# A change to a kernel

A Trainium2 kernel in Tile for eight cores. Each change is traced through the code before it is run; then its result is given, and at the end why.

## The inputs

From the reference program:

~~~python
D_MODEL = 2048
BATCH = 1
SEQ = 512
DEPTH = 1
DEC_BATCH = 1
DEC_SEQ = 256
PAST_LEN = 128
ATTN_HEADS = 16
ATTN_HEAD_DIM = 128
ATTN_WIDTH = ATTN_HEADS * ATTN_HEAD_DIM
DILATED_PATTERNS = ((128, 1), (512, 4), (2048, 16))
N_BUCKETS = 32
BUCKET_MAX_DIST = 1024
SSM_HEADS = 32
SSM_HEAD_DIM = 64
SSM_WIDTH = SSM_HEADS * SSM_HEAD_DIM
SSM_GROUPS = 4
SSM_HEADS_PER_GROUP = SSM_HEADS // SSM_GROUPS
SSM_STATE = 128
CONV_WIDTH = 5
CHUNK = 128
CONV_CH = SSM_WIDTH + 2 * SSM_GROUPS * SSM_STATE
MIX_WIDTH = ATTN_WIDTH + SSM_WIDTH
IN_COLS = 4 * ATTN_WIDTH + SSM_WIDTH + CONV_CH + 2 * SSM_HEADS
EPS = 1e-6
kernel_name = "hybrid_dilated_attn_ssd_encoder"
_drawn_inputs = setup_float32
def setup_float32(seed: int = 0) -> dict:
    key = jax.random.key(0)
    ks = jax.random.split(key, 16)
    f32 = jnp.float32
    dt0 = jnp.exp(jax.random.uniform(ks[8], (DEPTH, SSM_HEADS), f32) * (math.log(0.1) - math.log(0.001))
                  + math.log(0.001))
    dt1 = jnp.exp(jax.random.uniform(ks[9], (DEPTH, SSM_HEADS), f32) * (math.log(0.1) - math.log(0.001))
                  + math.log(0.001))
    return {
        "x_prompt": jax.random.normal(ks[0], (BATCH, SEQ, D_MODEL), f32),
        "x_sample": jax.random.normal(ks[1], (DEC_BATCH, DEC_SEQ, D_MODEL), f32),
        "pre_norm_g": 1.0 + 0.1 * jax.random.normal(ks[2], (DEPTH, D_MODEL), f32),
        "w_in": jax.random.normal(ks[3], (DEPTH, D_MODEL, IN_COLS), f32) * D_MODEL ** -0.5,
        "rel_bias_table": 0.5 * jax.random.normal(ks[4], (N_BUCKETS, ATTN_HEADS), f32),
        "attn_norm_g": 1.0 + 0.1 * jax.random.normal(ks[5], (DEPTH, ATTN_WIDTH), f32),
        "conv_w": jax.random.normal(ks[6], (DEPTH, CONV_WIDTH, CONV_CH), f32) * CONV_WIDTH ** -0.5,
        "conv_b": 0.02 * jax.random.normal(ks[7], (DEPTH, CONV_CH), f32),
        "dt_bias_fwd": dt0 + jnp.log(-jnp.expm1(-dt0)),
        "dt_bias_bwd": dt1 + jnp.log(-jnp.expm1(-dt1)),
        "a_log_fwd": jnp.log(jax.random.uniform(ks[10], (DEPTH, SSM_HEADS), f32, 1.0, 16.0)),
        "a_log_bwd": jnp.log(jax.random.uniform(ks[11], (DEPTH, SSM_HEADS), f32, 1.0, 16.0)),
        "d_skip": 1.0 + 0.1 * jax.random.normal(ks[12], (DEPTH, SSM_HEADS), f32),
        "ssm_norm_g": 1.0 + 0.1 * jax.random.normal(ks[13], (DEPTH, SSM_WIDTH), f32),
        "w_out": jax.random.normal(ks[14], (DEPTH, MIX_WIDTH, D_MODEL), f32) * MIX_WIDTH ** -0.5,
        "post_norm_g": 1.0 + 0.1 * jax.random.normal(ks[15], (DEPTH, D_MODEL), f32),
    }
def setup_float32(seed=0):
    import zlib
    import numpy as np
    out = dict(_drawn_inputs(seed))
    spreads = {}
    factors = {'conv_b': 2.956}
    for name, (base, spread) in spreads.items():
        noise = np.random.default_rng([zlib.crc32(name.encode()), seed]).standard_normal(out[name].shape)
        drawn = base * np.exp(spread * noise) if base else spread * noise
        out[name] = __import__('jax').numpy.asarray(drawn.astype(out[name].dtype))
    for name, factor in factors.items():
        out[name] = (out[name] * factor).astype(out[name].dtype)
    return out
def setup_inputs():
    return {k: jnp.asarray(v).astype(jnp.bfloat16) for k, v in setup_float32(0).items()}
~~~

## The kernel

This version passes the check below. Parts that the changes do not touch are left out, as marked.

~~~python
import contextlib
import math
import numpy as np
import ml_dtypes
import concourse.bass as bass
from concourse import mybir
BF = mybir.dt.bfloat16
F32 = mybir.dt.float32
AF = mybir.ActivationFunctionType
OP = mybir.AluOpType
AX = mybir.AxisListType
G8 = [list(range(8))]
EPS = 1e-6
C8 = ("core_a", "core_b", "hbm")
def input_shard_spec():
    return {
        "rel_bias_table": (None, C8),
        "attn_norm_g": (None, C8),
        "dt_bias_fwd": (None, C8),
        "dt_bias_bwd": (None, C8),
        "a_log_fwd": (None, C8),
        "a_log_bwd": (None, C8),
# ... lines 23 to 27 left out
def _bucket(rel):
    nb, max_exact = 16, 8
    n = np.abs(rel)
    nf = np.maximum(n, 1).astype(np.float32)
    large = max_exact + (
        np.log(nf / np.float32(max_exact)).astype(np.float32)
        / np.float32(math.log(1024 / max_exact)) * np.float32(nb - max_exact)
    ).astype(np.int32)
    large = np.minimum(large, nb - 1)
    return np.where(rel > 0, nb, 0) + np.where(n < max_exact, n, large)
# ... lines 38 to 54 left out
def kernel(tc, ins, outs):
    nc = tc.nc
    with tc.manual_schedule():
        _body(tc, nc, ins, outs)
def _body(tc, nc, ins, outs):
# ... lines 60 to 64 left out
    scr = nc.dram_tensor("bias_scr", [2, 128, 1024], F32)
    SC = 1.0 / math.sqrt(128.0)
# ... lines 67 to 70 left out
    with contextlib.ExitStack() as st:
# ... lines 72 to 74 left out
        pj = st.enter_context(tc.psum_pool(name="pj", bufs=3))
        ptr = st.enter_context(tc.psum_pool(name="ptr", bufs=2))
        pe_ = st.enter_context(tc.psum_pool(name="pe", bufs=2))
        py = st.enter_context(tc.psum_pool(name="py", bufs=1))
        wps_stack = contextlib.ExitStack()
        wps = wps_stack.enter_context(tc.sbuf_pool(name="ssmw", bufs=2))
        x96 = cp.tile([128, 2048], BF, name="x96", tag="b4a")[0:96, :]
        sync.dma_start(out=x96[0:64, :], in_=xp[0, bass.ds(pid * 64, 64), :])
        sync.dma_start(out=x96[64:96, :], in_=xs_in[0, bass.ds(pid * 32, 32), :])
        mats = cp.tile([128, 6, 128], BF, name="mats")
        ident = mats[:, 0, :]
        prow = cp.tile([16, 128], BF, name="prow")
        tabb = cp.tile([35, 2], BF, name="tabb")
        oneh = cp.tile([35, 1024], BF, name="oneh")
        act.dma_start(out=ident, in_=mats_d[:, 0, :])
        act.dma_start(out=prow[:], in_=ins["pre_norm_g"][0].rearrange("(k p) -> k p", p=128))
        warm = wps.tile([128, 512], BF, name="warm", bufs=1)
        dve.memset(warm[:], 0.0)
        wact = cp.tile([1, 2], F32, name="wact")
        dve.memset(wact[:], 0.0)
        act.activation(wact[:, 0:1], wact[:, 1:2], AF.Sqrt)
        w_bc = cp.tile([128, 16, 128], BF, name="w_bc")
        def w_tile(name):
            return cp.tile([128, 16, 264], BF, name=name, tag="w256", bufs=3)
        def load_w(name, off):
            t = w_tile(name)[:, :, 0:256]
            for h in range(2):
                sync.dma_start(out=t[:, h * 8:(h + 1) * 8, :], in_=wsrc[:, h * 8:(h + 1) * 8, bass.ds(off, 256)])
            return t
        bv = w_tile("bvt")[:].rearrange("p a b -> p (a b)")[:, 0:4096].bitcast(F32).rearrange("p (h c) -> p h c", h=2)
        w_xs = w_tile("w_xs")[:, :, 0:256]
        def load_bcxs(k0, k1):
            hs = slice(k0, k1)
            sync.dma_start(out=w_bc[:, hs, :], in_=wsrc[:, hs, bass.ds(pid * 128 + 12288, 128)])
            sync.dma_start(out=w_xs[:, hs, :], in_=wsrc[:, hs, bass.ds(pid * 256 + 10240, 256)])
        load_bcxs(0, 4)
        qrow = cp.tile([22, 128], BF, name="qrow")
        def load_rows():
            cw, cb = ins["conv_w"], ins["conv_b"]
            sync.dma_start(out=qrow[0:10, :], in_=cw[0, :, bass.ds(pid * 256, 256)])
            sync.dma_start(out=qrow[10:15, :], in_=cw[0, :, bass.ds(pid * 128 + 2048, 128)])
            sync.dma_start(out=qrow[15:17, :], in_=cb[:, bass.ds(pid * 256, 256)])
            sync.dma_start(out=qrow[17:18, :], in_=cb[:, bass.ds(pid * 128 + 2048, 128)])
            sync.dma_start(out=qrow[18:20, :], in_=ins["attn_norm_g"][0].rearrange("(k p) -> k p", p=128))
            sync.dma_start(out=qrow[20:22, :], in_=ins["ssm_norm_g"][0].rearrange("(k p) -> k p", p=128))
        mhalf = cp.tile([128, 25], F32, name="mhalf")
        pool.memset(mhalf[:, 0:24], -0.5)
        pool.memset(mhalf[:, 24:25], EPS)
        tz = wps.tile([128, 6, 256], BF, name="tz", bufs=1)
        u = [wps.tile([128, 776], BF, name=f"u{i}", bufs=1) for i in range(3)]
# ... lines 125 to 131 left out
        ones32 = cp.tile([96, 128], F32, name="ones32")
        pool.memset(ones32[:], 1.0)
        wps_ = py.tile([128, 512], F32, name="warmps", tag="y")
        def warm_pe(n, w=512):
            for _ in range(n):
                pe.matmul(wps_[:, 0:w], lhsT=warm[:, 128:256], rhs=warm[:, 0:w], start=True, stop=True)
        warm_pe(6)
        gpre = cp.tile([128, 16], BF, name="gpre")
        tpg = ptr.tile([128, 8, 128], BF, name="tp", tag="tp")
        pe.transpose(tpg[:, 0, 0:16], prow[:], ident[0:16, 0:16])
        dve.tensor_copy(out=gpre[:], in_=tpg[:, 0, 0:16])
        hloc = cp.tile([128, 16, 96], BF, name="hloc", tag="b3")
        CH = ((0, 2), (2, 2), (4, 4), (8, 4), (12, 4))
        hTp = [hp.tile([128, n, 8, 64], BF, name=f"hTp{c}", offset=k0 * 1536) for c, (k0, n) in enumerate(CH)]
        hTs = [hp.tile([128, n, 8, 32], BF, name=f"hTs{c}", offset=k0 * 1536 + n * 1024) for c, (k0, n) in enumerate(CH)]
        where = {k: (c, k - k0) for c, (k0, n) in enumerate(CH) for k in range(k0, k0 + n)}
        r_p = cp.tile([128, 8, 64], F32, name="r_p")
        r_s = cp.tile([128, 8, 32], F32, name="r_s")
        with tc.collective(replica_groups=G8, shared_outs=[t[:] for t in hTp + hTs], sems=len(CH)) as cc:
            incs = []
            for c, (k0, nk) in enumerate(CH):
                tp = ptr.tile([128, 8, 128], BF, name="tp", tag="tp")
                for k in range(nk):
                    pe.transpose(tp[:, k, 0:96], x96[:, (k0 + k) * 128:(k0 + k + 1) * 128], ident[0:96, 0:96])
                dve.tensor_tensor(out=hloc[:, k0:k0 + nk, :], in0=tp[:, 0:nk, 0:96],
                                  in1=gpre[:, k0:k0 + nk].unsqueeze(2).broadcast_to([128, nk, 96]), op=OP.mult)
                if c in (1, 2, 3):
                    k1 = CH[c + 1][0]
# ... lines 160 to 162 left out
                r = cc.sems[c]
                n = cc.remote_dma_broadcast_einops(hTp[c][:], hloc[:, k0:k0 + nk, 0:64], remote_sem=r, repeat="R p k t -> S p k R t")
                n += cc.remote_dma_broadcast_einops(hTs[c][:], hloc[:, k0:k0 + nk, 64:96], remote_sem=r, repeat="R p k t -> S p k R t")
                incs.append(n)
            load_rows()
            ss = cp.tile([96, 2], F32, name="ssx")
            for j in range(2):
                act.activation(tz[0:96, 0:4, :].rearrange("p a b -> p (a b)"), x96[:, j * 1024:j * 1024 + 1024], AF.Square, accum_out=ss[:, j:j + 1])
            rx = cp.tile([96, 2], F32, name="rx")
# ... lines 172 to 174 left out
            rdiag = cp.tile([96, 96], F32, name="rdiag")
            dve.tensor_scalar(out=rdiag[:], in0=ident[0:96, 0:96], scalar1=rx[:, 1:2], scalar2=None, op0=OP.mult)
            def bias_mm(h):
                for i in range(2):
                    psv = ptr.tile([128, 512], F32, name="psv", tag="tp")
                    pe.matmul(psv[:], lhsT=tabb[:, h:h + 1].broadcast_to([35, 128]), rhs=oneh[:, i * 512:(i + 1) * 512], start=True, stop=True)
                    act.copy(bv[:, h, i * 512:(i + 1) * 512], psv[:])
            bias_mm(0)
            warm_pe(9)
            act.activation(wact[:, 0:1], wact[:, 1:2], AF.Exp)
            r_loc = cp.tile([128, 96], F32, name="r_loc")
            def row_norms():
                psr = ptr.tile([128, 512], F32, name="psr", tag="tp")
                pe.matmul(psr[:, 0:96], lhsT=ones32[:], rhs=rdiag[:], start=True, stop=True)
                dve.tensor_copy(out=r_loc[:], in_=psr[:, 0:96])
# ... lines 190 to 197 left out
        def h_prompt(k):
            return hTp[where[k][0]][:, where[k][1]].rearrange("p r t -> p (r t)")
        def h_sample(k):
            return hTs[where[k][0]][:, where[k][1]].rearrange("p r t -> p (r t)")
        def h_tok(k, t):
            if t < 4:
                return h_prompt(k)[:, t * 128:(t + 1) * 128]
            return h_sample(k)[:, (t - 4) * 128:(t - 3) * 128]
        cwf = cp.tile([128, 18], F32, name="cwf")
        gatt = cp.tile([128, 4], F32, name="gatt")
        gssm = gatt[:, 2:4]
        pa = [pj.tile([128, 512], F32, name="pa", tag="pj") for _ in range(3)]
        pb = [pe_.tile([128, 512], F32, name="pbe", tag="e") for _ in range(2)] + [py.tile([128, 256], F32, name="pby", tag="y")]
        def cw(i, n):
            j = (17 if n == 5 else 10 + n) if i == 0 else 14 + i if n == 5 else 2 * n + i - 1
            return cwf[:, j:j + 1]
        def evac_u(i):
            for src, (o, n, r_) in zip((pa[i], pb[i]), rT):
                dve.tensor_tensor(out=u[i][:, o + 2 + 4 * (o > 0):o + 2 + 4 * (o > 0) + n], in0=src[:, 0:n], in1=r_, op=OP.mult)
        for c, (k0, nk) in enumerate(CH):
            for i, (w, j) in enumerate(((w_bc, 0), (w_xs, 0), (w_xs, 1))):
                for k in range(k0, k0 + nk):
                    l = w[:, k, j * 128:(j + 1) * 128]
                    pe.matmul(pa[i][:], lhsT=l, rhs=h_prompt(k), start=k == 0, stop=k == 15)
                    pe.matmul(pb[i][:, 0:256], lhsT=l, rhs=h_sample(k), start=k == 0, stop=k == 15)
                if c == 0 and i == 2:
                    bias_mm(1)
                    row_norms()
# ... lines 226 to 233 left out
                    dtb = cp.tile([128, 8], BF, name="dtb")
                    alog = cp.tile([128, 8], BF, name="alog")
                    dsk = cp.tile([128, 4], BF, name="dsk")
# ... lines 237 to 241 left out
                    TB = cp.tile([128, 2, 896], F32, name="TB")
                    for h in range(2):
                        sync.dma_start(out=TB[:, h, :], in_=bass.AP(scr, h * 128 * 1024 + 127, [[1023, 128], [1, 896]]))
                if c == 3 and i == 0:
                    tpq = ptr.tile([128, 8, 128], BF, name="tp", tag="tp")
# ... lines 247 to 249 left out
        rn = cp.tile([128, 2, 6], F32, name="rn")
        rj = cp.tile([128, 128], F32, name="rj", tag="b4a")
        for t in range(6):
            src = rT[0][2][:, t * 128:(t + 1) * 128] if t < 4 else rT[1][2][:, (t - 4) * 128:(t - 3) * 128]
            dve.scalar_tensor_tensor(out=rj[:], in0=src, scalar=1.0, in1=ident, op0=OP.mult, op1=OP.mult, accum_out=rn[:, 0, t:t + 1])
        dve.tensor_scalar(out=rn[:, 1, :], in0=rn[:, 0, :], scalar1=0.5, scalar2=None, op0=OP.mult)
        def conv_split(i, out):
            buf = cp.tile([128, 8, 768], BF, name="cbuf", tag="t12", bufs=2)[:].rearrange("p a b -> p (a b)").bitcast(F32)
            acc, prod = buf[:, 0:772], [buf[:, 772:1544], buf[:, 1544:2316]]
            act.activation(acc, u[i][:, 0:772], AF.Identity, scale=cw(i, 0), bias=cw(i, 5))
            yield
            for n in range(1, 5):
                p_ = prod[n % 2]
                act.activation(p_, u[i][:, n:n + 772], AF.Copy, scale=cw(i, n))
                pool.tensor_tensor(out=acc, in0=acc, in1=p_, op=OP.add)
                yield
            yield from conv_gate(acc, out)
        def conv_gate(acc, out):
            th = wps.tile([128, 772], F32, name="th", bufs=1)
            act.activation(th[:], acc, AF.Tanh)
            yield
            for o, a_, n in ((0, 0, 512), (512, 516, 256)):
                dve.scalar_tensor_tensor(out=out[:, o:o + n], in0=th[:, a_:a_ + n], scalar=1.0, in1=acc[:, a_:a_ + n],
                                         op0=OP.add, op1=OP.mult)
            yield
        def conv_steps(i, out):
            u_ = u[i]
            acc = wps.tile([128, 772], F32, name="acc", bufs=2)
            dve.tensor_scalar(out=acc[:], in0=u_[:, 0:772], scalar1=cw(i, 0), scalar2=cw(i, 5), op0=OP.mult, op1=OP.add)
            yield
            for n in range(1, 5):
                dve.scalar_tensor_tensor(out=acc[:], in0=u_[:, n:n + 772], scalar=cw(i, n), in1=acc[:], op0=OP.mult, op1=OP.add)
                yield
            yield from conv_gate(acc[:], out)
        def steps(gen, n):
            for _ in range(n):
                next(gen)
        dtr = cp.tile([128, 6, 8], F32, name="dtr")
        zg = cp.tile([128, 6, 256], BF, name="zg", tag="s1")
        def zs_tile(t):
            ps = pj.tile([128, 512], F32, name="pz", tag="pj")
            for k in range(16):
                pe.matmul(ps[:, 0:264], lhsT=h_tok(k, t), rhs=w_zs[:, k, :], start=k == 0, stop=k == 15)
            act.activation(tz[:, t, :], ps[:, 0:256], AF.Tanh, scale=rn[:, 1, t:t + 1])
            act.activation(zg[:, t, :], ps[:, 0:256], AF.Copy, scale=rn[:, 1, t:t + 1])
            act.activation(dtr[:, t, :], ps[:, 256:264], AF.Copy, scale=rn[:, 0, t:t + 1])
        bc_loc = wps.tile([128, 768], BF, name="bc_loc", bufs=1)
        xsT = [wps.tile([128, 768], BF, name=f"xsT{j}", bufs=1) for j in range(2)]
        c0, c1, c2 = conv_steps(0, bc_loc), conv_steps(1, xsT[0]), conv_split(2, xsT[1])
        bc_all = cp.tile([128, 8, 768], BF, name="bc_all", tag="t12", bufs=2)
        evac_u(0)
        steps(c0, 1)
        evac_u(2)
        steps(c2, 3)
        zs_tile(0)
        steps(c0, 1)
        evac_u(1)
        for _ in range(3):
            steps(c1, 1)
            steps(c0, 1)
        steps(c2, 1)
        steps(c0, 1)
        steps(c1, 1)
        steps(c0, 1)
        with tc.collective(replica_groups=G8, shared_outs=[bc_all[:]], sems=1) as cc:
            n = cc.remote_dma_broadcast_einops(bc_all[:], bc_loc[:], remote_sem=cc.sems[0], repeat="R p t -> S p R t")
            cc.wait_inc(cc.sems[0], n, acquire=[bc_all[:]])
        zs_tile(1)
        steps(c2, 1)
        steps(c1, 1)
        zs_tile(2)
        steps(c1, 2)
        steps(c2, 2)
        zs_tile(3)
        zs_tile(4)
        zs_tile(5)
        gpost = cp.tile([128, 256], BF, name="gpost")
        sync.dma_start(out=gpost[:], in_=ins["post_norm_g"][0].partition_broadcast(128))
        w_v = load_w("w_v", pid * 256 + 4096)
        w_za = load_w("w_za", pid * 256 + 6144)
        mats32 = cp.tile([128, 6, 128], F32, name="mats32", tag="s2")
        pool.tensor_copy(out=mats32[:], in_=mats[:])
        qT = cp.tile([128, 2, 768], BF, name="qT")
        kT = cp.tile([128, 2, 768], BF, name="kT")
        vn = cp.tile([128, 6, 256], BF, name="vn", tag="s2")
        zga = cp.tile([128, 2, 768], BF, name="zga", tag="b4a")
        done = set()
        P_, S_ = (0, 512, h_prompt, 2), (512, 256, h_sample, 4)
        def proj_units(w, j, name, evac, parts=(P_, S_)):
            for o, n, rhs, step in parts:
                ps = pj.tile([128, 512], F32, name="pq", tag="pj")
                for k in range(16):
                    pe.matmul(ps[:, 0:n], lhsT=w[:, k, j * 128:(j + 1) * 128], rhs=rhs(k), start=k == 0, stop=k == 15)
                    if k % step == step - 1:
                        if k == 15:
                            later = evac(ps, o, n)
                            yield 0.525
                            if callable(later):
                                later()
                        else:
                            yield 0.525
            done.add(name)
        def v_units(t):
            ps = pj.tile([128, 512], F32, name="pz", tag="pj")
            for k in range(16):
                pe.matmul(ps[:, 0:256], lhsT=h_tok(k, t), rhs=w_v[:, k, :], start=k == 0, stop=k == 15)
                if k % 4 == 3:
                    if k == 15:
                        act.activation(vn[:, t, :], ps[:, 0:256], AF.Copy, scale=rn[:, 0, t:t + 1])
                    yield 0.525
            done.add(("v", t))
        def za_evac(h):
            def f(ps, o, n):
                tza = wp.tile([128, 512], BF, name="tza", bufs=1)
                z1 = wp.tile([128, 512], F32, name="z1", bufs=1)
                dve.tensor_tensor(out=z1[:, 0:n], in0=ps[:, 0:n], in1=rT[o > 0][2], op=OP.mult)
                act.activation(tza[:, 0:n], z1[:, 0:n], AF.Tanh, scale=0.5)
                return lambda: dve.scalar_tensor_tensor(out=zga[:, h, o:o + n], in0=tza[:, 0:n], scalar=1.0, in1=z1[:, 0:n],
                                                        op0=OP.add, op1=OP.mult)
            return f
        def scaled(dst, h, c):
            def f(ps, o, n):
                dve.scalar_tensor_tensor(out=dst[:, h, o:o + n], in0=ps[:, 0:n], scalar=c, in1=rT[o > 0][2], op0=OP.mult, op1=OP.mult)
            return f
        def all_units():
            for h in range(2):
                yield from proj_units(w_q, h, ("q", h), scaled(qT, h, SC))
            for h in range(2):
                yield from proj_units(w_k, h, ("k", h), scaled(kT, h, 1.0))
            for t in (4, 5):
                yield from v_units(t)
            for h in range(2):
                yield from proj_units(w_za, h, ("zs", h), za_evac(h), (S_,))
            for t in range(4):
                yield from v_units(t)
            for h in range(2):
                yield from proj_units(w_za, h, ("z", h), za_evac(h), (P_,))
            for t in (4, 5, 0, 1):
                yield from out_ssm_units(t)
        units = all_units()
        def fill(us):
            while us > 0.2:
                c = next(units, None)
                if c is None:
                    return
                us -= c
        def fill_until(name):
            while name not in done:
                if next(units, None) is None:
                    return
        dve.tensor_tensor(out=dtr[:], in0=dtr[:], in1=dtb[:].unsqueeze(1).broadcast_to([128, 6, 8]), op=OP.add)
        dabs = cp.tile([128, 48], F32, name="dabs")
        dtrf = dtr[:].rearrange("p t h -> p (t h)")
        ea = cp.tile([128, 8], F32, name="ea")
# ... lines 404 to 407 left out
        diagD = wps.tile([128, 2, 128], BF, name="diagD", bufs=1)
# ... lines 409 to 411 left out
        dt = cp.tile([128, 6, 8], F32, name="dt")
        dve.scalar_tensor_tensor(out=dt[:].rearrange("p t h -> p (t h)"), in0=dtrf, scalar=0.0, in1=dabs[:], op0=OP.max, op1=OP.add)
        adt = cp.tile([128, 2, 6, 4], F32, name="adt")
# ... lines 415 to 417 left out
        V = {}
        for t in range(6):
            for di in range(2):
                V[di, t] = wps.tile([128, 4, 128], BF, name=f"V{di}", bufs=4)
# ... lines 422 to 425 left out
        BCT = cp.tile([128, 2, 768], BF, name="BCT", tag="m0")
        BT, CT = BCT[:, 0, :], BCT[:, 1, :]
        dve.tensor_copy(out=BT, in_=bc_all[:, bass.ds(grp, 1), :].rearrange("p a t -> p (a t)"))
        dve.tensor_copy(out=CT, in_=bc_all[:, bass.ds(grp + 4, 1), :].rearrange("p a t -> p (a t)"))
        def bch(ap):
            return ap.unsqueeze(2).broadcast_to([128, 4, 64])
        def v4(ap):
            return ap.rearrange("p (h d) -> p h d", h=4)
        Bn = wps.tile([128, 6, 128], BF, name="Bn", bufs=1)
        xn = wps.tile([128, 6, 256], BF, name="xn", bufs=1)
        def nat(t):
            tp = ptr.tile([128, 8, 128], BF, name="tp", tag="tp")
            pe.transpose(tp[:, 0, :], xsT[0][:, t * 128:(t + 1) * 128], ident)
            pe.transpose(tp[:, 1, :], xsT[1][:, t * 128:(t + 1) * 128], ident)
            pe.transpose(tp[:, 2, :], BT[:, t * 128:(t + 1) * 128], ident)
            dve.tensor_copy(out=xn[:, t, :], in_=tp[:, 0:2, :].rearrange("p a b -> p (a b)"))
            act.copy(Bn[:, t, :], tp[:, 2, :])
        psc = py.tile([128, 6, 24], F32, name="psc", tag="y")
# ... lines 444 to 447 left out
        eacd = cp.tile([128, 6, 6, 4], F32, name="eacd")
        act.activation(eacd[:].rearrange("p a t h -> p (a t h)"), psc[:].rearrange("p a b -> p (a b)"), AF.Exp)
        eac, cd = eacd[:, 0:4], eacd[:, 4:6]
        wst = cp.tile([128, 2, 6, 4], F32, name="wst")
        for di in range(2):
            dve.tensor_tensor(out=wst[:, di], in0=dt[:, :, di * 4:di * 4 + 4], in1=eac[:, 1 + 2 * di], op=OP.mult)
        for t in range(6):
            nat(t)
            fill(0.525)
        def zs_gate(t):
            dve.scalar_tensor_tensor(out=zg[:, t, :], in0=tz[:, t, :], scalar=1.0, in1=zg[:, t, :], op0=OP.add, op1=OP.mult)
        prev = {}
        def chain(di, seq):
            def weigh(c):
                xw = wps.tile([128, 256], BF, name="xw", bufs=6)
                dve.tensor_tensor(out=v4(xw[:]), in0=v4(xn[:, c, :]), in1=bch(wst[:, di, c, :]), op=OP.mult)
                return xw
            cur, xw = None, weigh(seq[0])
            yield
            for n, (a_, b_) in enumerate(zip(seq[:-1], seq[1:])):
                pst = pe_.tile([128, 512], F32, name="pst", tag="e")[:, 0:256]
                pe.matmul(pst, lhsT=Bn[:, a_, :], rhs=xw[:], start=True, stop=True)
                if n + 2 < len(seq):
                    xw = weigh(b_)
                pb16 = wps.tile([128, 256], BF, name=f"prev{di}_{b_}", bufs=1)
                if cur is None:
                    act.copy(pb16[:], pst)
                    if len(seq) > 2:
                        cur = wps.tile([128, 256], F32, name="cur", bufs=4)
                        dve.tensor_copy(out=cur[:], in_=pst)
                else:
                    nxt = wps.tile([128, 256], F32, name="cur", bufs=4)
                    dve.tensor_tensor(out=v4(nxt[:]), in0=v4(cur[:]), in1=bch(cd[:, di, a_, :]), op=OP.mult)
                    dve.tensor_tensor(out=nxt[:], in0=nxt[:], in1=pst, op=OP.add)
                    act.copy(pb16[:], nxt[:])
                    cur = nxt
                prev[(di, b_)] = pb16
                yield
# ... lines 486 to 495 left out
        yg = cp.tile([128, 6, 256], BF, name="yg", tag="s3")
        sss = cp.tile([128, 6], F32, name="sss")
        mixS = cp.tile([128, 2, 768], BF, name="mixS", tag="b3")
        Mts, xfs = {}, {}
        def ssm_decay(t):
            pse = pe_.tile([128, 512], F32, name="pse", tag="e")
            pe.matmul(pse[:], lhsT=mats[:, 3, :], rhs=V[0, t][:].rearrange("p h l -> p (h l)"), start=True, stop=False)
            pe.matmul(pse[:], lhsT=mats[:, 4, :], rhs=V[1, t][:].rearrange("p h l -> p (h l)"), start=False, stop=True)
            if t + 4 < 6:
                for di in range(2):
                    pool.tensor_tensor(out=V[di, t + 4][:], in0=mats[:, 1 + di, :].unsqueeze(1).broadcast_to([128, 4, 128]),
                                       in1=adt[:, di, t + 4, :].unsqueeze(2).broadcast_to([128, 4, 128]), op=OP.mult)
            psb = pe_.tile([128, 512], F32, name="psb", tag="e")
            pe.matmul(psb[:, 0:128], lhsT=BT[:, t * 128:(t + 1) * 128], rhs=CT[:, t * 128:(t + 1) * 128], start=True, stop=True)
            E_ = wps.tile([128, 4, 128], BF, name="E_")
            act.activation(E_[:].rearrange("p h l -> p (h l)"), pse[:], AF.Exp)
            for di in range(2):
                x_ = wps.tile([128, 256], BF, name=f"xf{di}")
                dve.tensor_tensor(out=v4(x_[:]), in0=v4(xn[:, t, :]), in1=bch(dt[:, t, di * 4:di * 4 + 4]), op=OP.mult)
                xfs[di, t] = x_
            cbs = []
            for di in range(2):
                cbm = wps.tile([128, 128], BF, name=f"cbm{di}")
                dve.tensor_tensor(out=cbm[:], in0=psb[:, 0:128], in1=mats[:, 1 + di, :], op=OP.mult)
                cbs.append(cbm)
            def masks():
                for di in range(2):
                    m_ = wps.tile([128, 4, 128], BF, name=f"Mt{di}")
                    dve.tensor_tensor(out=m_[:], in0=E_[:], in1=cbs[di][:].unsqueeze(1).broadcast_to([128, 4, 128]), op=OP.mult)
                    Mts[di, t] = m_
            return masks
        def ssm_out(t):
            dirs = [di for di in range(2) if (di, t) in prev]
            pso = pe_.tile([128, 512], F32, name="pso", tag="e")
            for di in dirs:
                pe.matmul(pso[:, di * 256:di * 256 + 256], lhsT=CT[:, t * 128:(t + 1) * 128], rhs=prev[(di, t)][:], start=True, stop=True)
            psy = py.tile([128, 256], F32, name="psy", tag="y")
# ... lines 533 to 539 left out
            for di in dirs:
                yo = wps.tile([128, 256], F32, name=f"yo{di}")
# ... lines 542 to 545 left out
            def gate():
                yt = wps.tile([128, 256], F32, name="yt")
                dve.tensor_tensor(out=yt[:], in0=psy[:], in1=ys[0][:], op=OP.add)
                pool.tensor_tensor(out=yg[:, t, :], in0=yt[:], in1=zg[:, t, :], op=OP.mult)
                ysq = wps.tile([128, 256], BF, name="ysq")
                act.activation(ysq[:], yg[:, t, :], AF.Square, accum_out=sss[:, t:t + 1])
            return gate
        def ssm_trans(t):
            tp = ptr.tile([128, 8, 128], BF, name="tp", tag="tp")
            for j in range(2):
                pe.transpose(tp[:, j, :], yg[:, t, j * 128:(j + 1) * 128], ident)
            for j in range(2):
                act.activation(mixS[:, j, t * 128:(t + 1) * 128], tp[:, j, :], AF.Copy, scale=gssm[:, j:j + 1])
        gate = None
        zs_gate(0)
        for t in range(9):
            if 1 <= t < 6:
                zs_gate(t)
            masks = ssm_decay(t) if t < 6 else None
            if gate:
                gate()
                gate = None
            fill(1.05)
            if masks:
                masks()
# ... lines 571 to 575 left out
        mixS_all = [cp.tile([128, 8, 768], BF, name=f"mixS_all{j}", tag="t12", bufs=2) for j in range(2)]
        sss_all = cp.tile([128, 8, 6], F32, name="sss_all")
        with tc.collective(replica_groups=G8, shared_outs=[sss_all[:]] + [t[:] for t in mixS_all], sems=3) as cc:
# ... lines 579 to 581 left out
            for j, (dst, src) in enumerate(parts):
                cc.wait_inc(cc.sems[j], ns[j], acquire=[dst[:]])
        wps_stack.close()
        fp = st.enter_context(tc.sbuf_pool(name="fin", bufs=1))
        def load_wo(i):
            t_ = w_tile(f"w_o{i}")[:, :, 0:256]
            for h in range(2):
                sync.dma_start(out=t_[:, h * 8:h * 8 + 8, :], in_=wosrc[:, i * 16 + h * 8:i * 16 + h * 8 + 8, :])
            return t_
        osb = cp.tile([128, 6, 256], BF, name="osb", tag="s1")
        rg = cp.tile([128, 2, 4, 6], F32, name="rg")
        def group_rms():
            sp = sss_all[:].rearrange("p (g two) t -> p g two t", two=2)
            dve.tensor_tensor(out=rg[:, 0], in0=sp[:, :, 0, :], in1=sp[:, :, 1, :], op=OP.add)
            dve.tensor_scalar(out=rg[:, 0], in0=rg[:, 0], scalar1=1.0 / 512, scalar2=EPS, op0=OP.mult, op1=OP.add)
            pool.tensor_tensor(out=rg[:, 1].rearrange("p g t -> p (g t)"), in0=rg[:, 0].rearrange("p g t -> p (g t)"),
                               in1=mhalf[:, 0:24], op=OP.pow)
        def out_ssm_units(t):
            tmp = fp.tile([128, 256], F32, name="tmp", tag="tmp", bufs=2)
            for g in range(4):
                ps = pj.tile([128, 512], F32, name="pz", tag="pj") if g % 2 == 0 else ptr.tile([128, 512], F32, name="pzt", tag="tp")
                o = ps[:, 0:256]
                for i in range(4):
                    R, j = 2 * g + i // 2, i % 2
                    pe.matmul(o, lhsT=mixS_all[j][:, R, t * 128:(t + 1) * 128], rhs=w_o[1][:, 2 * R + j, :], start=i == 0, stop=i == 3)
                r_ = rg[:, 1, g, t:t + 1]
                if g == 0:
                    act.activation(tmp[:], o, AF.Copy, scale=r_)
                else:
                    dve.scalar_tensor_tensor(out=osb[:, t, :] if g == 3 else tmp[:], in0=o, scalar=r_, in1=tmp[:],
                                             op0=OP.mult, op1=OP.add)
                yield 0.525
            done.add(("s", t))
        def out_ssm(t):
            for _ in out_ssm_units(t):
                pass
        PTp = [cp.tile([128, 4, 512], BF, name=f"PTp{h}") for h in range(2)]
        PTs = [cp.tile([128, 2, 256], BF, name=f"PTs{h}") for h in range(2)]
        def softmax(h, t):
            nk, base, it = (512, 0, t) if t < 4 else (256, 512, t - 4)
            pss = pe_.tile([128, 512], F32, name="pss", tag="e")
            pe.matmul(pss[:, 0:nk], lhsT=qT[:, h, t * 128:(t + 1) * 128], rhs=kT[:, h, base:base + nk], start=True, stop=True)
            sn = wp.tile([128, 512], F32, name="sn", bufs=3)
            nm = wp.tile([128, 3], F32, name="nm", bufs=4)
# ... lines 626 to 628 left out
            pr = wp.tile([128, 512], BF, name="pr", bufs=3)
            act.activation(pr[:, 0:nk], sn[:, 0:nk], AF.Exp, scale=-1.0, bias=nm[:, 0:1], accum_out=nm[:, 1:2])
            def normalize():
                dve.reciprocal(out=nm[:, 2:3], in_=nm[:, 1:2])
                dve.tensor_scalar(out=pr[:, 0:nk], in0=pr[:, 0:nk], scalar1=nm[:, 2:3], scalar2=None, op0=OP.mult)
            def transpose():
                tp = ptr.tile([128, 8, 128], BF, name="tp", tag="tp")
                for jt in range(nk // 128):
                    pe.transpose(tp[:, jt, :], pr[:, jt * 128:(jt + 1) * 128], ident)
                dst = PTp[h] if t < 4 else PTs[h]
                dve.tensor_copy(out=dst[:, :, it * 128:(it + 1) * 128], in_=tp[:, 0:nk // 128, :])
            return normalize, transpose
        gh = cp.tile([128, 2], F32, name="gh")
        dve.tensor_scalar(out=gh[:], in0=gatt[:, 0:2], scalar1=0.5, scalar2=None, op0=OP.mult)
        mixA = cp.tile([128, 2, 768], BF, name="mixA", tag="m0")
        osq = cp.tile([128, 2, 768], BF, name="osq")
        def pv_mm(h, smp):
            po = pj.tile([128, 512], F32, name="po", tag="pj")
            for jt in range(2 if smp else 4):
                pe.matmul(po[:, 0:256] if smp else po[:], lhsT=vn[:, jt + 4 * smp, h * 128:(h + 1) * 128],
                          rhs=(PTs if smp else PTp)[h][:, jt, :], start=jt == 0, stop=jt == 3 - 2 * smp)
            return po
        def pv_gate(h, po, o, c, n):
            dve.scalar_tensor_tensor(out=mixA[:, h, o:o + n], in0=po[:, c:c + n], scalar=gh[:, h:h + 1], in1=zga[:, h, o:o + n],
                                     op0=OP.mult, op1=OP.mult)
        def pv_sq(h, po, o, n):
            act.activation(osq[:, h, o:o + n], po[:, 0:n], AF.Square)
        sso = cp.tile([128, 6], F32, name="sso")
        sso_s = cp.tile([128, 8, 2], F32, name="sso_s")
        sso_p = cp.tile([128, 8, 4], F32, name="sso_p")
        ra = cp.tile([128, 2, 6], F32, name="ra")
        def sumsq(t0, t1):
            psq = py.tile([128, 8], F32, name="psq", tag="y")
            for t in range(t0, t1):
                for h in range(2):
                    pe.matmul(psq[:, t:t + 1], lhsT=osq[:, h, t * 128:(t + 1) * 128], rhs=mats[:, 5, 0:1], start=h == 0, stop=h == 1)
            dve.tensor_copy(out=sso[:, t0:t1], in_=psq[:, t0:t1])
        def attn_rms(src, t0, t1):
            dve.tensor_reduce(out=ra[:, 0, t0:t1], in_=src[:].rearrange("p r t -> p t r"), axis=AX.X, op=OP.add)
            dve.tensor_scalar(out=ra[:, 0, t0:t1], in0=ra[:, 0, t0:t1], scalar1=1.0 / 2048, scalar2=EPS, op0=OP.mult, op1=OP.add)
            pool.tensor_tensor(out=ra[:, 1, t0:t1], in0=ra[:, 0, t0:t1], in1=mhalf[:, 0:t1 - t0], op=OP.pow)
        mA = [hp.tile([128, 8, 2, 256], BF, name=f"mixA_all{i}", offset=i * 8192) for i in range(2)]
        mA.append(fp.tile([128, 8, 2, 256], BF, name="mixA_all2"))
        fill_until(("k", 1))
        w_o = [None, load_wo(1)]
        xo = fp.tile([128, 6, 256], BF, name="xo")
# ... lines 675 to 677 left out
        for t in (2, 3):
            xls[t] = fp.tile([128, 8, 256], BF, name=f"xl{t}")
            sync.dma_start(out=xls[t][:].rearrange("p r c -> p (r c)"), in_=xp[0, t * 128:(t + 1) * 128, :])
        pend = []
        for i, (h, t) in enumerate([(h, t) for t in (4, 5, 0, 1, 2, 3) for h in range(2)]):
# ... lines 683 to 702 left out
            fill(1.05 if i < 5 else 1.575)
            if i == 11:
                attn_rms(sso_s, 4, 6)
            if len(pend) > 2:
                pend.pop(0)[1]()
            if w_o[0] is None and ("v", 3) in done:
                w_o[0] = load_wo(0)
        pend[0][0]()
# ... lines 711 to 718 left out
        with tc.collective(replica_groups=G8, shared_outs=[mA[0][:], mA[1][:], sso_p[:]], sems=3, stream="att1") as cc:
# ... lines 720 to 728 left out
            fill_until(("s", 4))
            sumsq(0, 4)
            ns.append(cc.remote_dma_broadcast_einops(sso_p[:], sso[:, 0:4], remote_sem=cc.sems[2], repeat="R p t -> S p R t"))
            for i, dst in enumerate(mA[0:2] + [sso_p]):
                cc.wait_inc(cc.sems[i], ns[i], acquire=[dst[:]])
        fill_until(("s", 5))
        fa = [fp.tile([128, 8, 256], BF, name=f"fa{t}") for t in range(2)]
        fl = {t: fp.tile([128, 8, 129], F32, name=f"fl{t}") for t in (2, 3)}
        fsm = fp.tile([128, 8, 2, 256], BF, name="fsm")
        sa = [fp.tile([128, 8, 1], F32, name=f"sa{t}") for t in range(2)]
        ssm_ = fp.tile([128, 8, 2], F32, name="ssm")
        dsts = {id_: t for id_, t in enumerate(fa + [fl[2], fl[3], fsm] + sa + [ssm_])}
        with tc.collective(replica_groups=G8, shared_outs=[f[:] for f in dsts.values()], sems=len(dsts), stream="fin") as cc:
            def send(dst, src, pat):
                i_ = next(i_ for i_, t in dsts.items() if t is dst)
                n_ = cc.remote_dma_broadcast_einops(dst[:], src, remote_sem=cc.sems[i_], repeat=f"R p {pat} -> S p R {pat}")
                cc.wait_inc(cc.sems[i_], n_, acquire=[dst[:]])
            pg = {}
            sl = {t: fp.tile([128, 1], F32, name=f"sl{t}") for t in range(2)}
            sls = fp.tile([128, 2], F32, name="sls")
            def out_attn(t):
                ps = pe_.tile([128, 512], F32, name="pzo", tag="e")
                m_, c = mA[t // 2], (t % 2) * 128
                for j in range(2):
                    for R in range(8):
                        pe.matmul(ps[:, 0:256], lhsT=m_[:, R, j, c:c + 128], rhs=w_o[0][:, 2 * R + j, :],
                                  start=R + j == 0, stop=R + j == 8)
                pre = fp.tile([128, 256], F32, name="pre", tag="pre", bufs=2)
                dve.scalar_tensor_tensor(out=pre[:], in0=ps[:, 0:256], scalar=ra[:, 1, t:t + 1], in1=osb[:, t, :],
                                         op0=OP.mult, op1=OP.add)
                psq_ = fp.tile([128, 256], BF, name="presq", tag="presq")
                if t in fl:
                    sb = fp.tile([128, 129], F32, name="sb", tag="sb", bufs=2)
                    act.activation(psq_[:], pre[:], AF.Square, accum_out=sb[:, 128:129])
                    dve.tensor_tensor(out=sb[:, 0:128].bitcast(BF), in0=pre[:], in1=gpost[:], op=OP.mult)
                    send(fl[t], sb[:], "c")
                    return
                act.activation(psq_[:], pre[:], AF.Square, accum_out=sl[t][:] if t < 4 else sls[:, t - 4:t - 3])
                if t < 4:
                    send(sa[t], sl[t][:], "c")
                elif t == 5:
                    send(ssm_, sls[:], "c")
                pg[t] = fp.tile([128, 256], F32, name="pg", tag="pg", bufs=2)
                dve.tensor_tensor(out=pg[t][:], in0=pre[:], in1=gpost[:], op=OP.mult)
            def rms(src, n=1):
                rf = fp.tile([128, 2, 2], F32, name="rf", tag="rf", bufs=3)
                dve.tensor_reduce(out=rf[:, 0, 0:n], in_=src, axis=AX.X, op=OP.add)
                act.activation(rf[:, 0, 0:n], rf[:, 0, 0:n], AF.Sqrt, scale=1.0 / 2048, bias=mhalf[:, 24:25])
                dve.reciprocal(out=rf[:, 1, 0:n], in_=rf[:, 0, 0:n])
                return rf[:, 1, :]
            def finish(t):
                fs = fp.tile([128, 256], BF, name="fs", tag="fs", bufs=2)
                r_ = rms(sa[t][:].rearrange("p r t -> p t r"))
                dve.scalar_tensor_tensor(out=fs[:], in0=pg[t][:], scalar=r_[:, 0:1], in1=xo[:, t, :], op0=OP.mult, op1=OP.add)
                send(fa[t], fs[:], "c")
                sync.dma_start(out=outs[0][0, t * 128:(t + 1) * 128, :], in_=fa[t][:].rearrange("p r c -> p (r c)"))
            def finish_sample():
                fs = fp.tile([128, 2, 256], BF, name="fss")
                r_ = rms(ssm_[:].rearrange("p r t -> p t r"), 2)
                for t in (4, 5):
                    dve.scalar_tensor_tensor(out=fs[:, t - 4, :], in0=pg[t][:], scalar=r_[:, t - 4:t - 3], in1=xo[:, t, :],
                                             op0=OP.mult, op1=OP.add)
                send(fsm, fs[:], "t c")
                for t in range(2):
                    sync.dma_start(out=outs[1][0, t * 128:(t + 1) * 128, :].rearrange("p (r c) -> p r c", r=8), in_=fsm[:, :, t, :])
            def finish_all(t):
                r_ = rms(fl[t][:, :, 128:129].rearrange("p r t -> p t r"))[:, 0:1]
                fb, xl = fl[t][:].bitcast(BF), xls[t]
                sc = fp.tile([128, 5, 256], BF, name="sc", tag="sc", bufs=2)
                dst = outs[0][0, t * 128:(t + 1) * 128, :]
                act.activation(sc[:, 0:2], fb[:, 2:4, 0:256], AF.Copy, scale=r_)
                dve.scalar_tensor_tensor(out=xl[:, 0:2, :], in0=fb[:, 0:2, 0:256], scalar=r_, in1=xl[:, 0:2, :], op0=OP.mult, op1=OP.add)
                act.activation(sc[:, 2:5], fb[:, 5:8, 0:256], AF.Copy, scale=r_)
                dve.tensor_tensor(out=xl[:, 2:4, :], in0=sc[:, 0:2], in1=xl[:, 2:4, :], op=OP.add)
                sync.dma_start(out=dst[:, 0:1024], in_=xl[:, 0:4, :].rearrange("p r c -> p (r c)"))
                dve.scalar_tensor_tensor(out=xl[:, 4:5, :], in0=fb[:, 4:5, 0:256], scalar=r_, in1=xl[:, 4:5, :], op0=OP.mult, op1=OP.add)
                dve.tensor_tensor(out=xl[:, 5:8, :], in0=sc[:, 2:5], in1=xl[:, 5:8, :], op=OP.add)
                sync.dma_start(out=dst[:, 1024:2048], in_=xl[:, 4:8, :].rearrange("p r c -> p (r c)"))
            out_attn(4)
            out_attn(5)
            fill(99)
            attn_rms(sso_p, 0, 4)
            finish_sample()
            out_attn(0)
            out_ssm(2)
            out_attn(1)
            finish(0)
            out_ssm(3)
            finish(1)
            out_attn(2)
            out_attn(3)
            finish_all(2)
            finish_all(3)
~~~

## The check

Each version is built for the chip and then run in the instruction-level simulator with its race detector on. The run must end, and the outputs must be finite and agree with the reference within bounds. A version can fail by a data race, a semaphore race, a deadlock, NaN or inf, wrong values, a read of memory that it has not written, or a refusal by the build. The simulator fills memory that was never written with NaN and refuses most reads of bytes that still belong to an earlier tile. Tile gives a tile its slot at its first write; tiles of one tag take their slots in the order in which the code first writes them, while other ready work may be reordered; a deadlock over slots is found when the kernel is built. The race detector takes semaphore waits and drains, with what follows from them, as order. Queue order serves between TensorE's matmuls and transposes, except in the row-tile case below; on another engine it does not order a compute instruction's write after an earlier compute instruction's read, whatever the distance. It also counts as data races, when nothing orders them, two engines on one PSUM bank and 32-partition quadrant, reads included; two matmuls from different row tiles of one tiling mode into one bank and quadrant; and two Pool instructions in which different Q7 cores both read or both write the same 16 partitions, the cores being counted from each operand's start partition. A wait on an engine's compute instruction covers its earlier compute instructions. Most reads of SBUF or PSUM bytes last written under another tensor's name are refused, padding included.

## Change 1, to the kernel above

~~~diff
--- before.py
+++ after.py
@@ -155,6 +155,7 @@
                     pe.transpose(tp[:, k, 0:96], x96[:, (k0 + k) * 128:(k0 + k + 1) * 128], ident[0:96, 0:96])
                 dve.tensor_tensor(out=hloc[:, k0:k0 + nk, :], in0=tp[:, 0:nk, 0:96],
                                   in1=gpre[:, k0:k0 + nk].unsqueeze(2).broadcast_to([128, nk, 96]), op=OP.mult)
+                warm_pe(2, 256)
                 if c in (1, 2, 3):
                     k1 = CH[c + 1][0]
                     dve.tensor_copy(out=w_bc[0:1, k1:k1 + 1, 0:1], in_=hloc[0:1, k0:k0 + 1, 0:1])
@@ -180,7 +181,7 @@
                     pe.matmul(psv[:], lhsT=tabb[:, h:h + 1].broadcast_to([35, 128]), rhs=oneh[:, i * 512:(i + 1) * 512], start=True, stop=True)
                     act.copy(bv[:, h, i * 512:(i + 1) * 512], psv[:])
             bias_mm(0)
-            warm_pe(9)
+            warm_pe(4, 256)
             act.activation(wact[:, 0:1], wact[:, 1:2], AF.Exp)
             r_loc = cp.tile([128, 96], F32, name="r_loc")
             def row_norms():
@@ -222,6 +223,7 @@
                     pe.matmul(pb[i][:, 0:256], lhsT=l, rhs=h_sample(k), start=k == 0, stop=k == 15)
                 if c == 0 and i == 2:
                     bias_mm(1)
+                if c == 1 and i == 0:
                     row_norms()
                     with tc.collective(replica_groups=G8, shared_outs=[r_p[:], r_s[:]], sems=1, stream="rms") as cc:
                         n = cc.remote_dma_broadcast_einops(r_p[:], r_loc[:, 0:64], remote_sem=cc.sems[0], repeat="R p t -> S p R t")
@@ -255,13 +257,12 @@
         dve.tensor_scalar(out=rn[:, 1, :], in0=rn[:, 0, :], scalar1=0.5, scalar2=None, op0=OP.mult)
         def conv_split(i, out):
             buf = cp.tile([128, 8, 768], BF, name="cbuf", tag="t12", bufs=2)[:].rearrange("p a b -> p (a b)").bitcast(F32)
-            acc, prod = buf[:, 0:772], [buf[:, 772:1544], buf[:, 1544:2316]]
-            act.activation(acc, u[i][:, 0:772], AF.Identity, scale=cw(i, 0), bias=cw(i, 5))
+            acc, prod = buf[:, 0:772], buf[:, 772:1544]
+            pool.tensor_scalar(out=acc, in0=u[i][:, 0:772], scalar1=cw(i, 0), scalar2=cw(i, 5), op0=OP.mult, op1=OP.add)
             yield
             for n in range(1, 5):
-                p_ = prod[n % 2]
-                act.activation(p_, u[i][:, n:n + 772], AF.Copy, scale=cw(i, n))
-                pool.tensor_tensor(out=acc, in0=acc, in1=p_, op=OP.add)
+                pool.tensor_scalar(out=prod, in0=u[i][:, n:n + 772], scalar1=cw(i, n), scalar2=None, op0=OP.mult)
+                pool.tensor_tensor(out=acc, in0=acc, in1=prod, op=OP.add)
                 yield
             yield from conv_gate(acc, out)
         def conv_gate(acc, out):
@@ -307,22 +308,21 @@
         for _ in range(3):
             steps(c1, 1)
             steps(c0, 1)
-        steps(c2, 1)
+        zs_tile(1)
         steps(c0, 1)
+        zs_tile(2)
         steps(c1, 1)
         steps(c0, 1)
         with tc.collective(replica_groups=G8, shared_outs=[bc_all[:]], sems=1) as cc:
             n = cc.remote_dma_broadcast_einops(bc_all[:], bc_loc[:], remote_sem=cc.sems[0], repeat="R p t -> S p R t")
             cc.wait_inc(cc.sems[0], n, acquire=[bc_all[:]])
-        zs_tile(1)
-        steps(c2, 1)
+        steps(c2, 2)
         steps(c1, 1)
-        zs_tile(2)
+        zs_tile(3)
         steps(c1, 2)
-        steps(c2, 2)
-        zs_tile(3)
         zs_tile(4)
         zs_tile(5)
+        steps(c2, 2)
         gpost = cp.tile([128, 256], BF, name="gpost")
         sync.dma_start(out=gpost[:], in_=ins["post_norm_g"][0].partition_broadcast(128))
         w_v = load_w("w_v", pid * 256 + 4096)
@@ -384,8 +384,6 @@
                 yield from v_units(t)
             for h in range(2):
                 yield from proj_units(w_za, h, ("z", h), za_evac(h), (P_,))
-            for t in (4, 5, 0, 1):
-                yield from out_ssm_units(t)
         units = all_units()
         def fill(us):
             while us > 0.2:
@@ -451,11 +449,12 @@
         wst = cp.tile([128, 2, 6, 4], F32, name="wst")
         for di in range(2):
             dve.tensor_tensor(out=wst[:, di], in0=dt[:, :, di * 4:di * 4 + 4], in1=eac[:, 1 + 2 * di], op=OP.mult)
+        def zs_gate(t):
+            dve.scalar_tensor_tensor(out=zg[:, t, :], in0=tz[:, t, :], scalar=1.0, in1=zg[:, t, :], op0=OP.add, op1=OP.mult)
         for t in range(6):
             nat(t)
+            zs_gate(t)
             fill(0.525)
-        def zs_gate(t):
-            dve.scalar_tensor_tensor(out=zg[:, t, :], in0=tz[:, t, :], scalar=1.0, in1=zg[:, t, :], op0=OP.add, op1=OP.mult)
         prev = {}
         def chain(di, seq):
             def weigh(c):
@@ -557,10 +556,7 @@
             for j in range(2):
                 act.activation(mixS[:, j, t * 128:(t + 1) * 128], tp[:, j, :], AF.Copy, scale=gssm[:, j:j + 1])
         gate = None
-        zs_gate(0)
         for t in range(9):
-            if 1 <= t < 6:
-                zs_gate(t)
             masks = ssm_decay(t) if t < 6 else None
             if gate:
                 gate()
@@ -599,7 +595,8 @@
         def out_ssm_units(t):
             tmp = fp.tile([128, 256], F32, name="tmp", tag="tmp", bufs=2)
             for g in range(4):
-                ps = pj.tile([128, 512], F32, name="pz", tag="pj") if g % 2 == 0 else ptr.tile([128, 512], F32, name="pzt", tag="tp")
+                pl, tg = ((pj, "pj"), (ptr, "tp"), (pe_, "e"), (ptr, "tp"))[g]
+                ps = pl.tile([128, 512], F32, name="pz", tag=tg)
                 o = ps[:, 0:256]
                 for i in range(4):
                     R, j = 2 * g + i // 2, i % 2
@@ -636,7 +633,7 @@
                 for jt in range(nk // 128):
                     pe.transpose(tp[:, jt, :], pr[:, jt * 128:(jt + 1) * 128], ident)
                 dst = PTp[h] if t < 4 else PTs[h]
-                dve.tensor_copy(out=dst[:, :, it * 128:(it + 1) * 128], in_=tp[:, 0:nk // 128, :])
+                (act.copy if h and t < 4 else dve.tensor_copy)(out=dst[:, :, it * 128:(it + 1) * 128], in_=tp[:, 0:nk // 128, :])
             return normalize, transpose
         gh = cp.tile([128, 2], F32, name="gh")
         dve.tensor_scalar(out=gh[:], in0=gatt[:, 0:2], scalar1=0.5, scalar2=None, op0=OP.mult)
@@ -700,7 +697,7 @@
                 cc.wait_inc(cc.sems[1], n1, acquire=[sso_s[:]])
                 attS.close()
                 group_rms()
-            fill(1.05 if i < 5 else 1.575)
+            fill(1.05)
             if i == 11:
                 attn_rms(sso_s, 4, 6)
             if len(pend) > 2:
@@ -726,12 +723,12 @@
                                                          repeat="R p j t -> S p R j t"))
             for h in range(2):
                 pv_sq(h, pos[h], 0, 512)
-            fill_until(("s", 4))
+            out_ssm(4)
             sumsq(0, 4)
             ns.append(cc.remote_dma_broadcast_einops(sso_p[:], sso[:, 0:4], remote_sem=cc.sems[2], repeat="R p t -> S p R t"))
             for i, dst in enumerate(mA[0:2] + [sso_p]):
                 cc.wait_inc(cc.sems[i], ns[i], acquire=[dst[:]])
-        fill_until(("s", 5))
+        out_ssm(5)
         fa = [fp.tile([128, 8, 256], BF, name=f"fa{t}") for t in range(2)]
         fl = {t: fp.tile([128, 8, 129], F32, name=f"fl{t}") for t in (2, 3)}
         fsm = fp.tile([128, 8, 2, 256], BF, name="fsm")
@@ -806,16 +803,17 @@
                 sync.dma_start(out=dst[:, 1024:2048], in_=xl[:, 4:8, :].rearrange("p r c -> p (r c)"))
             out_attn(4)
             out_attn(5)
-            fill(99)
+            out_ssm(0)
             attn_rms(sso_p, 0, 4)
+            out_attn(0)
             finish_sample()
-            out_attn(0)
+            out_ssm(1)
+            finish(0)
+            out_attn(1)
             out_ssm(2)
-            out_attn(1)
-            finish(0)
-            out_ssm(3)
             finish(1)
             out_attn(2)
+            out_ssm(3)
             out_attn(3)
             finish_all(2)
             finish_all(3)
~~~

### Trace

1. The hunks in order.
- `warm_pe(2, 256)` in the CH loop and `warm_pe(4, 256)` for `warm_pe(9)`: PE writes into `wps_` (py, tag "y").
- `row_norms()` and its collective move from c=0,i=2 to c=1,i=0: `psr` (ptr, tag "tp"), `r_loc`, `r_p`, `r_s`.
- `conv_split`: three ACT forms become Pool `tensor_scalar`, and one `prod` replaces two.
- Step order: zs tiles 1 to 3 earlier, c2 steps regrouped.
- `all_units` loses `out_ssm_units`.
- `zs_gate` goes into the `nat` loop.
- `out_ssm_units`: PSUM from pj, ptr, pe_, ptr.
- The softmax transpose copy goes to ACT for h=1, t<4.
- `fill(1.05)` in every pass of the softmax loop.
- `fill_until(("s", 4))` and `fill_until(("s", 5))` become `out_ssm` calls.
- The tail is reordered: out_ssm(0), attn_rms, out_attn(0), finish_sample, out_ssm(1), finish(0), and so on.

2. Warm matmuls. Do the added writes meet another user of the "y" slot? `wps_` was first written by `warm_pe(6)`; the next "y" tile is `pby`, first written in the projection loop, after the last `warm_pe` call. Operands are `warm[:, 128:256]` and `warm[:, 0:256]`, both inside the memset 512 columns. All writers are PE with start=True on full rows. Closed by `dve.memset(warm[:], 0.0)`.

3. `row_norms` later. Its inputs `ones32` and `rdiag` are written before. At c=1,i=0 `psr` takes a "tp" slot after the two `psv` tiles of `bias_mm(1)`, each emptied by `act.copy`. The first printed consumers of `rT` are the `rj` loop and `evac_u`, both after the c loop. Part of the rest of that block is left out, and nothing is said about it.

4. `conv_split`. `buf` is 8*768 bf16 = 6144, or 3072 fp32 after the bitcast; `prod` ends at 1544. Operands are all SBUF, which GpSimd may touch; `cw(2, 0)` is cwf column 10, `cw(2, 5)` column 16, both fp32 `[128, 1]`. Each trip writes `prod`, reads it, then overwrites it in the next trip. Could a different Q7 core still be reading? Every operand starts at partition 0, so core k keeps partitions 16k to 16k+15; the write-after-read needs Tile's wait, and both accesses are to the tracked tile `cbuf`. Closed by `acc, prod = buf[:, 0:772], buf[:, 772:1544]`, two disjoint ranges of one tile.

5. Generator counts. Each conv generator has 7 yields (1 + 4 + 2). c0: 1+1+3+1+1 = 7. c1: 3+1+1+2 = 7. c2: 3+2+2 = 7. `th` has one buffer: c0 writes it in its step 6 and reads it in step 7, with only c1's step 4 between; c1's steps 6 and 7 are adjacent, then c2's. No `th` is needed while another is live. On tag "t12", `cbuf` is written first and `bc_all` second, with two slots; unchanged.

6. zs tiles. All of 0 to 5 still run once. `pz` for t=1 and t=2 comes after `evac_u(1)`, so the three `pa` tiles have their readers ahead. `zs_gate(t)` in the `nat` loop follows every `zs_tile`; each t is gated once. If it ran twice the value would change, but both old call sites are removed.

7. Unit supply. `all_units` now holds 24+24+8+8+16+16 = 96 yields, and ("v", 3) is entered in `done` when pull 81 is made. `fill_until(("k", 1))` guarantees 49 pulls; twelve `fill(1.05)` add 24, giving 73. Would `w_o[0]` then stay None? Left-out lines of the softmax loop and the earlier fills decide how many more pulls occur, so this is not settled from the printed text. Likewise the final `later()` of ("z", 1) depends on left-out lines.

8. `out_ssm` order. `osb` is written for 4, 5 before `out_attn(4)` and `out_attn(5)`; 0 before `out_attn(0)`; 1, 2, 3 each before its consumer. `ra[:, 1, 0:4]` comes from `attn_rms(sso_p, 0, 4)` ahead of `out_attn(0)`. For g=2 the PSUM slot is tag "e" (two slots); earlier "e" tiles, `pss` and `pzo`, have their reading DVE instructions earlier in the code. Closed by `dve.scalar_tensor_tensor(out=pre[:], in0=ps[:, 0:256], ...)`.

9. ACT copy. `act.copy` reads bf16 PSUM and writes SBUF `[128, 4, 128]`, legal for ScalarE; all of `PTp[1]` then comes from ACT, each column block written once.

10. Tail, slots of tag "pg": `pg[t] = fp.tile([128, 256], F32, name="pg", tag="pg", bufs=2)`. Run by hand.
- `out_attn(4)`: `pg[4]` first written by DVE, slot 0.
- `out_attn(5)`: `pg[5]`, slot 1. `send(ssm_, ...)` is issued.
- `out_ssm(0)`, `attn_rms`: no pg.
- `out_attn(0)`: `dve.tensor_tensor(out=pg[t][:], in0=pre[:], in1=gpost[:], op=OP.mult)` needs a third slot. Slot 0 is free only once `pg[4]` has had its last reader.

Where is that reader? Only in `finish_sample`: `dve.scalar_tensor_tensor(out=fs[:, t - 4, :], in0=pg[t][:], ...)` for t in (4, 5). In the old order `finish_sample()` stood before `out_attn(0)`, so two slots were enough. Now it stands after.

11. Could the reading DVE instructions go first? They do not depend on `pg[0]`; a scheduler free to reorder could issue them ahead. But the body runs under `with tc.manual_schedule():`, a name that points to code order. With VectorE's instructions kept in that order, the `pg[0]` write waiting for its slot holds the later reads of `pg[4]` behind it. The release of slot 0 waits on those reads, and the write waits on that release: a cycle inside one engine. Other printed places keep reads ahead of reuse, such as V[di, t + 4] written after the matmuls that read V[di, t]. That fits code order, though it does not prove it.

12. Other tail tags. "pre" has two buffers, and each tile is read within its own `out_attn`. "rf" has three and "tmp" two, each consumed locally. `finish(0)` reads `pg[0]` before `out_attn(1)` writes `pg[1]`, so after the sample tiles there is no further excess. The single trouble is three live pg tiles (4, 5, 0) against two slots.

13. Weighing. The conv, zs, PSUM and gate moves close. The unit count of step 7 stays open on unseen lines and would be a build error if it left `w_o[0]` None. The pg cycle rests on printed lines and holds on every schedule that keeps code order on DVE; only reordering of `finish_sample` ahead of the blocked write would avoid it. The forecast is that the build finds a deadlock over the "pg" slots.

Verdict before the run: it deadlocks (chance of passing: 14 in 100).

### Result

The version deadlocked.

~~~text
concourse.bass_interp.DeadlockException: Deadlock detected!
Tile pg_1857 (needed by I-1858, InstTensorTensor from kernel.py::769) is waiting for a slot of tag 'pg' (without tag= or offset=, a tile's tag is its name) of pool 'fin' (bufs=2); all of that tag's slots are held by pg_1779, pg_1804.
Tile pz_1936 (needed by I-1937, InstMatmult from kernel.py::603) is waiting for a slot of tag 'tp' of pool 'ptr' (bufs=2); all of that tag's slots are held by pz_1877, pz_1889.
If the tiles on a line above must be live at the same time, raise bufs= for their tag or give some of them another tag.
Core 0, ins I-1861, InstTensorReduce from kernel.py::772 deadlocked waiting for instruction I-1858, InstTensorTensor from kernel.py::769 to start in instruction I-1861
Core 0, ins I-1862, InstActivation from kernel.py::773 deadlocked waiting for instruction I-1861, InstTensorReduce from kernel.py::772 to complete in instruction I-1862
Core 0, ins I-1863, InstReciprocal from kernel.py::774 deadlocked waiting for instruction I-1862, InstActivation from kernel.py::773 to complete in instruction I-1863
Core 0, ins I-1863, InstReciprocal from kernel.py::774 deadlocked waiting for instruction I-1861, InstTensorReduce from kernel.py::772 to start in instruction I-1863
Core 0, ins I-1864, InstTensorScalarPtr from kernel.py::786 deadlocked waiting for instruction I-1863, InstReciprocal from kernel.py::774 to complete in instruction I-1864
Core 0, ins I-1865, InstTensorScalarPtr from kernel.py::786 deadlocked waiting for instruction I-1863, InstReciprocal from kernel.py::774 to complete in instruction I-1865
Core 0, ins I-1865, InstTensorScalarPtr from kernel.py::786 deadlocked waiting for instruction I-1864, InstTensorScalarPtr from kernel.py::786 to start in instruction I-1865
Core 0, ins I-1866, InstRemoteDMABroadcastHostgenTriggerAnt from kernel.py::741 deadlocked waiting for instruction I-1865, InstTensorScalarPtr from kernel.py::786 to complete in instruction I-1866
[cut]
~~~

## Trying a fix

Step 10 found it: `pg_1857` is `pg[0]`, held out by `pg_1779` and `pg_1804`, tiles of 4 and 5; I-1864 and I-1865 are their readers. The `tp` line follows. A third buffer is needed; unlike moving `finish_sample()`, it keeps the new order. No other printed tag slips.

~~~diff
--- before.py
+++ after.py
@@ -766,5 +766,5 @@
                 elif t == 5:
                     send(ssm_, sls[:], "c")
-                pg[t] = fp.tile([128, 256], F32, name="pg", tag="pg", bufs=2)
+                pg[t] = fp.tile([128, 256], F32, name="pg", tag="pg", bufs=3)
                 dve.tensor_tensor(out=pg[t][:], in0=pre[:], in1=gpost[:], op=OP.mult)
             def rms(src, n=1):
~~~

`pg[0]` gets its own slot, so the DVE write no longer waits for `finish_sample()`. `pg[1]` comes after both sample tiles are read. The new buffer costs 1 KiB per partition in pool `fin`; the total rests partly on left-out lines, but the closed `ssmw` pool looks larger, so it likely fits. Step 7's last `later()` also rests on left-out lines and could still show, as could a race the deadlock hid. Chance of passing: 77 in 100.

The patched version passed the check.

The run confirms that a third `pg` slot is enough for tiles 4, 5 and 0, that pool `fin` has room for it, and that no fault or race lay behind the deadlock. The size of `ssmw` was a guess at left-out lines. The patch cures the fault and gives up 1 KiB per partition, no part of the change. The other hunks passed only together, and nothing was run on a chip.

## Why change 1 failed

A tile takes its slot at its first write, and a slot comes free only after its tile's last access, here a read; both writer and readers here are VectorE instructions kept in code order. That a tile takes its slot at its first write is printed with the check, and the wait of I-1861 on I-1858 bears the order out. Before the change, `finish_sample()` stood ahead of `out_attn(0)`, so `bufs=2` covered the two sample tiles and, after them, `pg[0]` and `pg[1]`. The change puts it behind, so the write of `pg[0]` waits for readers that are queued after it.

On a chip. The build stops while the instructions are being ordered, so no program exists and nothing reaches a chip.

The trace in hindsight. Steps 10 and 11 decided it. Step 11 partly guessed that `manual_schedule` keeps code order; the I-1861 wait on I-1858 confirms it here.

Step 1 is false in "three ACT forms become Pool": two activations are replaced. Step 4 is false in "`cw(2, 0)` is cwf column 10": 2*0+2-1 gives column 1; 10 belongs to `cw(0, 0)`. Step 5 is inexact in "with only c1's step 4 between": `zs_tile(2)` also stands between c0's steps 6 and 7, though it does not touch `th`.

Step 8 rested on left-out softmax lines for the reader of `pss`. Step 7's doubts about `w_o[0]` and the last `later()` also rested on left-out lines; the patched version's pass settles them, as it alters only the `pg` buffer count. Step 12 looked for no knock-on wait on `tp`, which the message lists.

To carry over. When a change moves a consumer such as `finish_sample` behind another producer of the same tag, count the tiles live at each first write against `bufs`, and check whether their last readers are queued behind that write on its engine, or wait for something that is.
